# Final expert's output and closing sums: evacuation of the down-projection PSUM bank, the scatter-by-matmul onto the token totals, and the post-FFN norm and gate

A Trainium2 kernel in raw Bass, reviewed for correctness before it was run.

## The reference

~~~python
import jax
import jax.numpy as jnp
from jax import lax
import numpy as np
D_MODEL = 1024
BATCH = 1
SEQ = 128
DEPTH = 1
DEC_BATCH = 1
DEC_SEQ = 512
PAST_LEN = 128
GRID_W = 64
HEAD_DIM = 64
N_HEADS_A = D_MODEL // 2 // HEAD_DIM
N_KV_A = N_HEADS_A // 4
N_HEADS_B = D_MODEL // 2 // HEAD_DIM
N_KV_B = N_HEADS_B // 4
Q_A_W = N_HEADS_A * HEAD_DIM
KV_A_W = N_KV_A * HEAD_DIM
Q_B_W = N_HEADS_B * HEAD_DIM
KV_B_W = N_KV_B * HEAD_DIM
IN_W = Q_A_W + 2 * KV_A_W + Q_B_W + 2 * KV_B_W
MIX_W = Q_A_W + Q_B_W
BLOCK = 128
WINDOW = 128
ROPE_THETA = 10000.0
N_EXPERTS = 16
CAPACITY_FACTOR = 2
D_FF_EXPERT = D_MODEL
N_MOD = 6
EPS = 1e-6
NEG_INF = -1e30
kernel_name = 'hybrid_dit_prefix_gqa_swa_ec_moe_step'
def rms_norm(x, g):
    xf = x.astype(jnp.float32)
    y = xf * lax.rsqrt(jnp.mean(xf * xf, axis=-1, keepdims=True) + EPS)
    return y.astype(x.dtype) * g
def _rope_1d(x, pos):
    half = x.shape[-1] // 2
    freqs = ROPE_THETA ** (-jnp.arange(half, dtype=jnp.float32) / half)
    ang = pos[:, None] * freqs[None, :]
    cos = jnp.cos(ang)[:, None, :].astype(x.dtype)
    sin = jnp.sin(ang)[:, None, :].astype(x.dtype)
    x1, x2 = x[..., :half], x[..., half:]
    return jnp.concatenate([x1 * cos - x2 * sin, x2 * cos + x1 * sin], axis=-1)
def rope_2d(x, rows, cols):
    half = x.shape[-1] // 2
    return jnp.concatenate([_rope_1d(x[..., :half], rows), _rope_1d(x[..., half:], cols)], axis=-1)
def grid_positions(n_tokens):
    rows_n = n_tokens // GRID_W
    rows = jnp.repeat(jnp.arange(rows_n, dtype=jnp.float32), GRID_W)
    cols = jnp.tile(jnp.arange(GRID_W, dtype=jnp.float32), rows_n)
    return rows, cols
def softmax_with_sink(s, sink):
    m = jnp.maximum(jnp.max(s, axis=-1, keepdims=True), sink)
    e = jnp.exp(s - m)
    return e / (jnp.sum(e, axis=-1, keepdims=True) + jnp.exp(sink - m))
def modulation(cond, w_ada, b_ada):
    m = jnp.einsum('btd,dk->btk', jax.nn.silu(cond), w_ada) + b_ada
    return jnp.split(m, N_MOD, axis=-1)
def modulate(x, g, shift, scale):
    return rms_norm(x, g) * (1.0 + scale) + shift
def attn_projections(h, w_in, g_qa, g_ka):
    B, T, _ = h.shape
    p = jnp.einsum('btd,dk->btk', h, w_in)
    c1 = Q_A_W
    c2 = c1 + KV_A_W
    c3 = c2 + KV_A_W
    c4 = c3 + Q_B_W
    c5 = c4 + KV_B_W
    qa, ka, va, qb, kb, vb = jnp.split(p, [c1, c2, c3, c4, c5], axis=-1)
    heads = lambda t: t.reshape(B, T, -1, HEAD_DIM)
    qa = rms_norm(heads(qa), g_qa)
    ka = rms_norm(heads(ka), g_ka)
    return qa, ka, heads(va), heads(qb), heads(kb), heads(vb)
def blocked_gqa(q, k, v, sink=None):
    B, T, H, d = q.shape
    KV = k.shape[2]
    G = H // KV
    nb = T // BLOCK
    scale = d ** -0.5
    qb = q.reshape(B, nb, BLOCK, KV, G, d).transpose(1, 0, 2, 3, 4, 5)
    sink_f = None if sink is None else sink.astype(jnp.float32).reshape(1, KV, G, 1, 1)
    def one_block(q_blk):
        s = jnp.einsum('bqkgd,bskd->bkgqs', q_blk, k, preferred_element_type=jnp.float32) * scale
        p = jax.nn.softmax(s, axis=-1) if sink_f is None else softmax_with_sink(s, sink_f)
        return jnp.einsum('bkgqs,bskd->bqkgd', p.astype(v.dtype), v)
    o = lax.map(one_block, qb)
    return o.transpose(1, 0, 2, 3, 4, 5).reshape(B, T, H * d)
def windowed_gqa_with_ctx(q, k, v, k_ctx, v_ctx, sink):
    B, T, H, d = q.shape
    KV = k.shape[2]
    G = H // KV
    P = k_ctx.shape[1]
    nb = T // BLOCK
    scale = d ** -0.5
    pad = ((0, 0), (BLOCK, BLOCK), (0, 0), (0, 0))
    kp = jnp.pad(k, pad).reshape(B, nb + 2, BLOCK, KV, d)
    vp = jnp.pad(v, pad).reshape(B, nb + 2, BLOCK, KV, d)
    kb = jnp.concatenate([kp[:, :nb], kp[:, 1:nb + 1], kp[:, 2:]], axis=2)
    vb = jnp.concatenate([vp[:, :nb], vp[:, 1:nb + 1], vp[:, 2:]], axis=2)
    qb = q.reshape(B, nb, BLOCK, KV, G, d)
    s_loc = jnp.einsum('bnqkgd,bnskd->bnkgqs', qb, kb, preferred_element_type=jnp.float32) * scale
    blk = jnp.arange(nb)[:, None] * BLOCK
    qpos = blk + jnp.arange(BLOCK)[None, :]
    kpos = blk - BLOCK + jnp.arange(3 * BLOCK)[None, :]
    diff = kpos[:, None, :] - qpos[:, :, None]
    valid = (jnp.abs(diff) <= WINDOW) & (kpos[:, None, :] >= 0) & (kpos[:, None, :] < T)
    s_loc = jnp.where(valid[None, :, None, None, :, :], s_loc, NEG_INF)
    s_ctx = jnp.einsum('bnqkgd,bskd->bnkgqs', qb, k_ctx, preferred_element_type=jnp.float32) * scale
    s = jnp.concatenate([s_ctx, s_loc], axis=-1)
    p = softmax_with_sink(s, sink.astype(jnp.float32).reshape(1, 1, KV, G, 1, 1)).astype(v.dtype)
    o = (jnp.einsum('bnkgqs,bskd->bnqkgd', p[..., :P], v_ctx)
         + jnp.einsum('bnkgqs,bnskd->bnqkgd', p[..., P:], vb))
    return o.reshape(B, T, H * d)
def expert_choice_moe(h, w_router, w_gate, w_up, w_down):
    B, T, D = h.shape
    cap = CAPACITY_FACTOR * T // N_EXPERTS
    logits = jnp.einsum('btd,de->bte', h, w_router, preferred_element_type=jnp.float32)
    aff = jax.nn.softmax(logits, axis=-1)
    g, idx = lax.top_k(jnp.swapaxes(aff, 1, 2), cap)
    xg = jax.vmap(lambda hb, ib: hb[ib])(h, idx)
    a = jnp.einsum('becd,edf->becf', xg, w_gate)
    u = jnp.einsum('becd,edf->becf', xg, w_up)
    y = jnp.einsum('becf,efd->becd', jax.nn.silu(a) * u, w_down) * g[..., None].astype(h.dtype)
    return jax.vmap(lambda yb, ib: jnp.zeros((T, D), yb.dtype).at[ib.reshape(-1)].add(yb.reshape(-1, D)))(y, idx)
def ffn_sublayer(x, shift, scale, gate, g_pre_ffn, w_router, w_gate, w_up, w_down, g_post_ffn):
    h = modulate(x, g_pre_ffn, shift, scale)
    return x + gate * rms_norm(expert_choice_moe(h, w_router, w_gate, w_up, w_down), g_post_ffn)
def context_layer(x, c_ctx, w_ada, b_ada, g_pre_attn, w_in, g_qa, g_ka, sink_b, w_out,
                  g_post_attn, g_pre_ffn, w_router, w_gate, w_up, w_down, g_post_ffn):
    sh1, sc1, gt1, sh2, sc2, gt2 = modulation(c_ctx[None, None, :], w_ada, b_ada)
    h = modulate(x, g_pre_attn, sh1, sc1)
    qa, ka, va, qb, kb, vb = attn_projections(h, w_in, g_qa, g_ka)
    oa = blocked_gqa(qa, ka, va)
    ob = blocked_gqa(qb, kb, vb, sink_b)
    o = jnp.einsum('btk,kd->btd', jnp.concatenate([oa, ob], axis=-1), w_out)
    x = x + gt1 * rms_norm(o, g_post_attn)
    x = ffn_sublayer(x, sh2, sc2, gt2, g_pre_ffn, w_router, w_gate, w_up, w_down, g_post_ffn)
    return x, ka, va, kb, vb
def latent_layer(x, c, k_a_ctx, v_a_ctx, k_b_ctx, v_b_ctx, rows, cols, w_ada, b_ada, g_pre_attn,
                 w_in, g_qa, g_ka, sink_b, w_out, g_post_attn, g_pre_ffn, w_router, w_gate,
                 w_up, w_down, g_post_ffn):
    sh1, sc1, gt1, sh2, sc2, gt2 = modulation(c[:, None, :], w_ada, b_ada)
    h = modulate(x, g_pre_attn, sh1, sc1)
    qa, ka, va, qb, kb, vb = attn_projections(h, w_in, g_qa, g_ka)
    qa, ka = rope_2d(qa, rows, cols), rope_2d(ka, rows, cols)
    qb, kb = rope_2d(qb, rows, cols), rope_2d(kb, rows, cols)
    oa = blocked_gqa(qa, jnp.concatenate([k_a_ctx, ka], axis=1), jnp.concatenate([v_a_ctx, va], axis=1))
    ob = windowed_gqa_with_ctx(qb, kb, vb, k_b_ctx, v_b_ctx, sink_b)
    o = jnp.einsum('btk,kd->btd', jnp.concatenate([oa, ob], axis=-1), w_out)
    x = x + gt1 * rms_norm(o, g_post_attn)
    return ffn_sublayer(x, sh2, sc2, gt2, g_pre_ffn, w_router, w_gate, w_up, w_down, g_post_ffn)
def setup_inputs(seed: int = 0) -> dict:
    key = jax.random.key(seed)
    ks = jax.random.split(key, 24)
    f32 = jnp.float32
    def nrm(k, shape, scale=1.0):
        return jax.random.normal(k, shape, f32) * scale
    def gain(k, shape):
        return 1.0 + 0.05 * jax.random.normal(k, shape, f32)
    return {
        'x_prompt': nrm(ks[0], (BATCH, SEQ, D_MODEL)),
        'x_sample': nrm(ks[1], (DEC_BATCH, DEC_SEQ, D_MODEL)),
        'cache_a_k': nrm(ks[2], (DEC_BATCH, DEPTH, PAST_LEN, N_KV_A, HEAD_DIM)),
        'cache_a_v': nrm(ks[3], (DEC_BATCH, DEPTH, PAST_LEN, N_KV_A, HEAD_DIM)),
        'cache_b_k': nrm(ks[4], (DEC_BATCH, DEPTH, PAST_LEN, N_KV_B, HEAD_DIM)),
        'cache_b_v': nrm(ks[5], (DEC_BATCH, DEPTH, PAST_LEN, N_KV_B, HEAD_DIM)),
        'c': nrm(ks[6], (DEC_BATCH, D_MODEL)),
        'c_ctx': nrm(ks[7], (D_MODEL,)),
        'w_ada': nrm(ks[8], (DEPTH, D_MODEL, N_MOD * D_MODEL), 0.5 * D_MODEL ** -0.5),
        'b_ada': nrm(ks[9], (DEPTH, N_MOD * D_MODEL), 0.02),
        'g_pre_attn': gain(ks[10], (DEPTH, D_MODEL)),
        'w_in': nrm(ks[11], (DEPTH, D_MODEL, IN_W), D_MODEL ** -0.5),
        'g_qa': gain(ks[12], (DEPTH, HEAD_DIM)),
        'g_ka': gain(ks[13], (DEPTH, HEAD_DIM)),
        'sink_b': nrm(ks[14], (DEPTH, N_HEADS_B), 0.5),
        'w_out': nrm(ks[15], (DEPTH, MIX_W, D_MODEL), MIX_W ** -0.5),
        'g_post_attn': gain(ks[16], (DEPTH, D_MODEL)),
        'g_pre_ffn': gain(ks[17], (DEPTH, D_MODEL)),
        'w_router': nrm(ks[18], (DEPTH, D_MODEL, N_EXPERTS), D_MODEL ** -0.5),
        'w_gate': nrm(ks[19], (DEPTH, N_EXPERTS, D_MODEL, D_FF_EXPERT), D_MODEL ** -0.5),
        'w_up': nrm(ks[20], (DEPTH, N_EXPERTS, D_MODEL, D_FF_EXPERT), D_MODEL ** -0.5),
        'w_down': nrm(ks[21], (DEPTH, N_EXPERTS, D_FF_EXPERT, D_MODEL), D_FF_EXPERT ** -0.5),
        'g_post_ffn': gain(ks[22], (DEPTH, D_MODEL)),
    }
def reference(x_prompt, x_sample, cache_a_k, cache_a_v, cache_b_k, cache_b_v, c, c_ctx,
              w_ada, b_ada, g_pre_attn, w_in, g_qa, g_ka, sink_b, w_out, g_post_attn,
              g_pre_ffn, w_router, w_gate, w_up, w_down, g_post_ffn):
    rows, cols = grid_positions(x_sample.shape[1])
    y_prompt = x_prompt
    y_sample = x_sample
    ak_list, av_list, bk_list, bv_list = [], [], [], []
    for l in range(DEPTH):
        y_prompt, ka, va, kb, vb = context_layer(
            y_prompt, c_ctx, w_ada[l], b_ada[l], g_pre_attn[l], w_in[l], g_qa[l], g_ka[l],
            sink_b[l], w_out[l], g_post_attn[l], g_pre_ffn[l], w_router[l], w_gate[l],
            w_up[l], w_down[l], g_post_ffn[l])
        ak_list.append(ka)
        av_list.append(va)
        bk_list.append(kb)
        bv_list.append(vb)
        y_sample = latent_layer(
            y_sample, c, cache_a_k[:, l], cache_a_v[:, l], cache_b_k[:, l], cache_b_v[:, l],
            rows, cols, w_ada[l], b_ada[l], g_pre_attn[l], w_in[l], g_qa[l], g_ka[l],
            sink_b[l], w_out[l], g_post_attn[l], g_pre_ffn[l], w_router[l], w_gate[l],
            w_up[l], w_down[l], g_post_ffn[l])
    new_a_k = jnp.stack(ak_list, axis=1)
    new_a_v = jnp.stack(av_list, axis=1)
    new_b_k = jnp.stack(bk_list, axis=1)
    new_b_v = jnp.stack(bv_list, axis=1)
    return (y_prompt, y_sample, new_a_k, new_a_v, new_b_k, new_b_v)
_drawn_inputs = setup_inputs
def setup_inputs(seed=0):
    import zlib
    import numpy as np
    out = dict(_drawn_inputs(seed))
    spreads = {}
    factors = {'g_qa': 3.173, 'sink_b': 8.0, 'g_post_ffn': 4.092}
    for name, (base, spread) in spreads.items():
        noise = np.random.default_rng([zlib.crc32(name.encode()), seed]).standard_normal(out[name].shape)
        drawn = base * np.exp(spread * noise) if base else spread * noise
        out[name] = jnp.asarray(drawn.astype(out[name].dtype))
    for name, factor in factors.items():
        out[name] = (out[name] * factor).astype(out[name].dtype)
    return out
~~~

## The kernel before

This version failed with a data race:

~~~text
PsumBankConflict: PSUM bank conflict (core 0): DVE READ(ps) and the earlier Activation READ(ps) both use PSUM bank 3, partitions 0-31, and nothing orders them: the earlier instruction is Activation instruction #422 and engine DVE is only synchronized with Activation instructions through #421. Two engines may not access one 2048-byte PSUM bank within the same 32-partition quadrant at the same time, reads included and whether or not their bytes overlap (here partitions 0-127 on Activation and 0-127 on DVE): the bank is one single-ported RAM per partition and the hardware does not arbitrate. On trn2 the NEFF runs to completion and NRT reports TRAINIUM_NC_ERROR_TYPE_PSUM_COLLISION (NRT_EXEC_COMPLETED_WITH_ERR, code 1004), a colliding read can return corrupted data and a colliding Activation or DVE write is mostly dropped; measured for every pairing of a PE write, an Activation read or write and a DVE read or write in one block, clean across quadrants and across banks. Order the two with a semaphore wait, or put them on different banks. (neuron-cc's scheduler fences such pairs, in a pass concourse does not run; Tile serializes the accesses to each PSUM bank.)
Prior Instruction I-4018 : ACT Activation wait:S[down_b]>=16 out=[dt.float32@reg1_set+3840:[[5120, 128], [1, 256]]] in=[dt.float32@ps_set+1536:[[4096, 128], [1, 256]], 0, 1, 0] func=ActivationFunctionType.Copy  update:S[y_copied_l]++1
[cut]
~~~

Parts that the change does not touch are left out, as marked.

~~~python
from contextlib import ExitStack
import numpy as np
import concourse.bass as bass
from concourse import mybir
F32 = mybir.dt.float32
F32R = mybir.dt.float32r
I32 = mybir.dt.int32
U32 = mybir.dt.uint32
ALU = mybir.AluOpType
ACT = mybir.ActivationFunctionType
AX = mybir.AxisListType
P = 128
D = 1024
KC = D // P
CTX = 128
LAT = 512
TILES = (CTX + LAT) // P
LT = LAT // P
TOK = CTX + LAT
DH = 64
HEADS = 8
PAIRS = HEADS // 2
E = 16
CAP_L = 2 * LAT // E
CAP_C = 2 * CTX // E
CPAD = 32
HALF = D // 2
QUART = D // 4
N_MOD = 6
EPS = 1e-6
SLOTS = 6
UNIT = 4096
NEG = -1e30
CTX_ROWS = 4 * CTX + 4 * (CPAD - CAP_C)
UNITS = ([("ada", m, h) for m in (0, 1) for h in (0, 1)] + [("win", 0, 0), ("win", 1, 0)]
         + [("ada", m, h) for m in (2, 3) for h in (0, 1)] + [("ada", 4, 0), ("win", 2, 0)]
         + [("ada", 4, 1), ("ada", 5, 0), ("ada", 5, 1)] + [("wout", 0, h) for h in (0, 1)])
UNIT_SLOT = [1, 2, 3, 4, 5, 0, 2, 3, 4, 2, 3, 5, 4, 2, 3, 4, 5]
ADA_AFTER = {2: 2, 5: 3, 8: 4, 11: 5}
COLS = {0: 0, 1: 1, 3: 2, 4: 3}
OUT_ORDER = [1, 2, 3, 4, 0]
HEAD_UNITS = ([(0, h, t) for t in range(TILES) for h in range(HEADS)]
              + [(1, h, t) for t in OUT_ORDER for h in range(HEADS)])
A_UNITS = TILES * HEADS
SUM_BANKS = {0: (0, 6, 1), 1: (5, 7, 1), 2: (0, 2, 1), 3: (2, 8, 5), 4: (3, 5, 1)}
SUMMED_BY_PE = (2, 3, 4)
# ... lines 47 to 50 left out
KEY_AT = {-1: 2 * P, 0: 0, 1: P, 2: 3 * P, 3: 4 * P}
WINDOWS = {1: [0, 1, -1], 2: [0, 1, -1, 2], 3: [1, -1, 2, 3], 4: [-1, 2, 3]}
# ... lines 53 to 65 left out
def build(nc, A, out):
    ctx = ExitStack()
    with ctx:
        def sb(name, n, dt=F32):
            return ctx.enter_context(nc.sbuf_tensor(name, [P, n], dt))
# ... lines 71 to 74 left out
        def sem(name):
            return ctx.enter_context(nc.semaphore(name))
        def dram(name, shape):
            return nc.dram_tensor(name, shape, F32, kind="Internal").ap()
# ... lines 79 to 162 left out
        aT_c = reg1[:, 3584:3840].rearrange("p (j q s) -> p j q s", j=2, q=4)
        y_l, y_c = reg1[:, 3840:4352], reg1[:, 4352:4608]
        squares = ring[:, 0:D]
        number_l, number_c = ring[:, D:D + LAT], ring[:, D + LAT:D + TOK]
# ... lines 167 to 172 left out
        ps = ctx.enter_context(nc.psum_tensor("ps", [P, 8, 512], F32))
# ... lines 174 to 237 left out
        xe_turned, xe_scaled, xe_ready = sem("xe_turned"), sem("xe_scaled"), sem("xe_ready")
        gate_a, gate_b, up_a, up_b, down_a, down_b = (sem(n) for n in (
            "gate_a", "gate_b", "up_a", "up_b", "down_a", "down_b"))
        up_c, silu_done = sem("up_c"), sem("silu_done")
        act_l_ready, act_l_turned = sem("act_l_ready"), sem("act_l_turned")
# ... lines 243 to 246 left out
        numbered, last_rows, put_on_ready = sem("numbered"), sem("last_rows"), sem("put_on_ready")
        down_c, y_copied_l, y_copied_c = sem("down_c"), sem("y_copied_l"), sem("y_copied_c")
        put_on, f_added, f_gated, f_ready = sem("put_on"), sem("f_added"), sem("f_gated"), sem("f_ready")
        stored = sem("stored")
        dve_step, held_ops = sem("dve_step"), sem("held_ops")
        N_EARLY = 6
        N_CONSTS = 17
        LOADS = [sum((2 if UNITS[v][:2] == ("win", 0) else 1) for v in range(len(UNITS)) if slot_of(v) == s)
# ... lines 255 to 257 left out
        def _(sp):
# ... lines 259 to 316 left out
            def refill(e, kind, odd=False):
                used = ((gate_a, gate_b), (up_a, up_b), (down_a, down_b))[kind]
                for half in (0, 1):
                    sp.wait_ge(used[half], e - 1 if kind == 0 else e)
# ... lines 321 to 345 left out
        def _(pe):
# ... lines 347 to 584 left out
            G, U, GC, Y, YC, TX, TC, TA = (ps[:, b, :] for b in range(8))
# ... lines 586 to 616 left out
                        last = pe.matmul(o[32 * q:32 * q + 32, :], x[:, c % 2, c // 2, :],
                                         w[:, j, q * QUART:(q + 1) * QUART], start=(c == 0), stop=(c == KC - 1))
                return last
            pe.wait_ge(rows_ready, 1)
            pe.wait_ge(gate_ready, 8)
            turn_rows(0)
            def gate_product(pair, odd, half):
                gate_in(half, pair, odd)
                s = SLOTS * odd + half
                product_c(s, GC[:, 0:QUART], xT_c[odd])
                product_l(s, G, xT_l[odd]).then_inc((gate_a, gate_b)[half], 1)
            def expert(e, odd, following, final=False):
                weight_in(2, e)
                pe.wait_ge(silu_done, e * 2 + 2)
                product_c(2, GC[:, QUART:], xT_c[odd])
                product_l(2, U, xT_l[odd]).then_inc(up_a, 1)
                if not final:
                    turn_rows(e + 1)
                weight_in(3, e)
                product_c(3, GC[:, QUART:], xT_c[odd]).then_inc(up_c, 1)
                product_l(3, U, xT_l[odd]).then_inc(up_b, 1)
                pe.wait_ge(act_c_ready, e + 1)
                if following:
                    pe.wait_ge(xe_ready, e + 2)
                    gate_product(*following, 0)
                for j in range(2):
                    last = pe.transpose(TC[:, QUART + j * P:QUART + (j + 1) * P], a_c[:, j * P:(j + 1) * P],
                                        ident[:, :])
                last.then_inc(act_c_turned, 1)
                pe.wait_ge(act_l_ready, e + 1)
                for j in range(4):
                    last = pe.transpose(TA[:, j * P:(j + 1) * P], a_l[:, j * P:(j + 1) * P], ident[:, :])
                last.then_inc(act_l_turned, 1)
                if following:
                    gate_product(*following, 1)
                pe.wait_ge(y_ready, e + 1)
                weight_in(4, e)
                pe.wait_ge(actT_c_ready, e + 1)
                product_c(4, YC[:, 0:QUART], aT_c)
                if final:
                    weight_in(5, e)
                    product_c(5, YC[:, 0:QUART], aT_c).then_inc(down_c, 1)
                    pe.wait_ge(actT_l_ready, e + 1)
                    product_l(4, Y, aT_l).then_inc(down_a, 1)
                    product_l(5, Y, aT_l).then_inc(down_b, 1)
                    return
                pe.wait_ge(actT_l_ready, e + 1)
                product_l(4, Y, aT_l).then_inc(down_a, 1)
                weight_in(5, e)
                product_c(5, YC[:, 0:QUART], aT_c)
                product_l(5, Y, aT_l).then_inc(down_b, 1)
            pe.wait_ge(xe_ready, 1)
            gate_product(0, 0, 0)
            gate_product(0, 0, 1)
            with pe.Fori(0, E // 2 - 1) as pair:
                expert(pair * 2, 0, (pair, 1))
                expert(pair * 2 + 1, 1, (pair + 1, 0))
            expert(E - 2, 0, (E // 2 - 1, 1))
            expert(E - 1, 1, None, final=True)
            def total_onto(t, n):
                pe.wait_ge(sum_in[t], 16)
                pe.matmul(sums_at(t)[:, n, :], ident[:, :], total[:, t, n * HALF:(n + 1) * HALF], start=True, stop=False)
            def last_onto(t):
                for n in (0, 1):
                    last = pe.matmul(sums_at(t)[:, n, :], put_on_l[64 * n:64 * n + 64, (t - 1) * P:t * P],
                                     y_l[64 * n:64 * n + 64, :], start=t not in SUMMED_BY_PE, stop=True)
                last.then_inc(put_on, 1)
            pe.wait_ge(put_on_ready, 1)
            pe.wait_ge(y_copied_c, 1)
            pe.wait_ge(silu_done, 2 * E)
            pe.wait_ge(actT_l_ready, E)
            for q in range(4):
                last = pe.matmul(ps[:, (0, 1, 2, 5)[q], 0:QUART], put_on_c[32 * q:32 * q + 32, :],
                                 y_c[32 * q:32 * q + 32, :], start=True, stop=True)
            last.then_inc(put_on, 1)
            pe.wait_ge(f_added, 1)
            total_onto(2, 0)
            pe.wait_ge(y_copied_l, 2)
            last_onto(1)
            total_onto(2, 1)
            last_onto(2)
            for t in (3, 4):
                total_onto(t, 0)
                total_onto(t, 1)
                last_onto(t)
        @block.scalar
        def _(act):
            n_loads = [0]
            def load(dst, src, **how):
                act.dma_start(dst, src, **how).then_inc(consts_in, 16)
                n_loads[0] += 1
            act.dma_start(ident[:, :], A["identity"]).then_inc(early_in, 16)
            act.dma_start(gpre[:, :], A["g_pre_columns"]).then_inc(early_in, 16)
            b_rows = A["b_ada"][0].rearrange("(m q n) -> q m n", m=N_MOD, q=4)
            act.wait_ge(bias_cleared, 1)
            for q in range(4):
                act.dma_start(modq[32 * q:32 * q + 2, :, :], b_rows[q:q + 1].to_broadcast([2, N_MOD, QUART]))\
                    .then_inc(early_in, 16)
            act.wait_ge(cond_in, 16)
            act.wait_ge(silu_cleared, 1)
            act.activation(silu[:, :, 0:2], cvec[:, :].rearrange("p (c k) -> p k c", c=2), ACT.Silu).then_inc(silu_ready, 1)
            for t in range(TILES):
                act.wait_ge(x_loaded[t], 16)
                act.activation(xn[:, t, :], x_in[:, t, :], ACT.Square, accum_out=ss1[:, t:t + 1]).then_inc(x_squared, 1)
            for t in range(TILES):
                act.wait_ge(x_rstd, t + 1)
                act.activation(x_in[:, t, :], x_in[:, t, :], ACT.Identity, scale=rs1[:, t:t + 1]).then_inc(x_normed, 1)
            for c in range(KC):
                act.wait_ge(xt_done, c + 1)
                act.activation(hT[:, c, 0:P], ps[:, 5 + c % 2, 0:P], ACT.Copy).then_inc(htc_raw, 1)
            load(cache[:, 0:P], A["cache_a_k"][0, 0].rearrange("t h d -> t (h d)"))
            load(cache[:, P:2 * P], A["cache_a_v"][0, 0].rearrange("t h d -> t (h d)"))
            load(cache[:, 2 * P:3 * P], A["cache_b_k"][0, 0].rearrange("t h d -> t (h d)"))
            load(cache[:, 3 * P:4 * P], A["cache_b_v"][0, 0].rearrange("t h d -> t (h d)"))
            load(gqk[:, 0:DH], A["g_qa"].to_broadcast([P, DH]))
            load(gqk[:, DH:2 * DH], A["g_ka"].to_broadcast([P, DH]))
            load(rope[:, :, :, :].rearrange("p a t d -> p (a t) d"),
                 A["rope_tables"].rearrange("a (t p) d -> p (a t) d", p=P))
            load(sink[:, :], A["sink_b"].to_broadcast([P, HEADS]))
            load(wr[:, :].rearrange("p (c e) -> p c e", e=E), A["w_router"][0].rearrange("(c p) e -> p c e", p=P))
            for n, name in enumerate(("g_post_attn", "g_post_ffn")):
                rows = A[name].rearrange("a (q n) -> q a n", q=4)
                for q in range(4):
                    load(gpost[32 * q:32 * q + 32, n * QUART:(n + 1) * QUART], rows[q].to_broadcast([32, QUART]))
            assert n_loads[0] == N_CONSTS
            act.wait_ge(modcol_ready, 2)
            for c in range(KC):
                act.wait_ge(htc_raw, c + 1)
                act.activation(hT[:, c, 0:P], hT[:, c, 0:P], ACT.Identity, bias=cmod[:, 0, 0, c:c + 1],
                               scale=cmod[:, 1, 0, c:c + 1]).then_inc(htc_ready, 1)
            def high_part(k):
                if k == 0:
                    act.wait_ge(consts_in, 16 * N_CONSTS)
                else:
                    act.wait_ge(rot_ready, k)
                if k >= 2:
                    act.wait_ge(qk_turned, k - 1)
                for src, dst in part_sources(k):
                    last = act.activation(dst[:, 0].bitcast(F32R), src, ACT.Copy)
                last.then_inc(high_ready, 1)
            def first_half_out(k):
                act.wait_ge(qk_turned, k + 1)
                bank = ps[:, (5 if k % 2 else 2), :].rearrange("p (b n) -> p b n", b=4)
                s, t = divmod(k - 1, TILES)
                if k == 0 or s == 0:
                    at = KEY_AT[-1] if k == 0 else (TOK if t == 0 else KEY_AT[t - 1])
                    dst = kT[0][:, :, at:at + P]
                else:
                    if k == TILES + 1:
                        act.wait_ge(added_l, 16)
                        act.wait_ge(added_c, 16)
                        act.wait_ge(pad_cleared, 16)
                    dst = qT[s - 1][:, 0:4, t * P:(t + 1) * P]
                act.activation(dst, bank, ACT.Copy).then_inc(qkT_act, 1)
            for i in range(3 * TILES):
                s, t = divmod(i, TILES)
# ... lines 773 to 779 left out
                if s < 2:
# ... lines 781 to 783 left out
                    act.activation(sq[:, 0:n], ps[:, i % 2, 0:n], ACT.Square).then_inc(sq_ready, 1)
                act.activation(dst, ps[:, i % 2, :], ACT.Copy).then_inc(nat_ready, 1)
                high_part(i)
                if i >= 1:
# ... lines 788 to 808 left out
            def copy_gate(n, r):
# ... lines 810 to 812 left out
                act.activation(gate_rows[:, cond, half * HALF:(half + 1) * HALF], ps[:, bank, :],
                               ACT.Copy).then_inc(gate_ready, 1)
            def square_out(o):
                t = OUT_ORDER[o]
# ... lines 817 to 828 left out
                t = OUT_ORDER[o]
                act.wait_ge(xn_ready, o + 1)
                if t == 0:
                    act.dma_start(rows_c[0:4 * CTX].rearrange("(p q) n -> p (q n)", q=4), xn[:, 0, :]).then_inc(rows_stored, 16)
                else:
                    act.dma_start(rows_l[2 * (t - 1) * P:2 * t * P].rearrange("(p q) n -> p (q n)", q=2),
                                  xn[:, t, :]).then_inc(rows_stored, 16)
            def copy_pT(u):
                g, h, t = HEAD_UNITS[u]
                act.wait_ge(probs_turned, u + 1)
                k = u // 2
                if k >= 2:
                    act.wait_ge(pv_done, k - 1)
                n = key_count(g, t)
                act.activation(pT[:, k % 2, u % 2, 0:n], two[2][:, 0:n], ACT.Copy).then_inc(pT_ready, 1)
            exponentials(0)
            for u in range(n_units):
                if u:
                    copy_pT(u - 1)
                if u + 1 < n_units:
                    exponentials(u + 1)
                if u == 0:
                    first_half_out(3 * TILES)
                o, j = divmod(u - A_UNITS, HEADS)
                if o >= 2 and j in (0, 2, 3, 4):
                    {0: square_out, 2: square_x1, 3: normalise_x1, 4: store_rows}[j](o - 2)
                if o == 0 and j < 4:
                    copy_gate(0, j)
            copy_pT(n_units - 1)
            for step in (square_out, square_x1, normalise_x1, store_rows):
                step(3)
            square_out(4)
            act.wait_ge(logits_ready, 1)
            act.activation(expl[:, 1:, :], logit[:, 1:, :], ACT.Exp).then_inc(logits_exp, 1)
            square_x1(4)
            normalise_x1(4)
            store_rows(4)
            for half in (0, 1):
                act.wait_ge(xn_turned, 2 * TILES - 1 + half)
                for c in range(4):
                    k = 4 * half + c
                    last = act.activation(h2T[:, k, 0:P], out_at(4)[:, half, c * P:(c + 1) * P], ACT.Identity,
                                          bias=cmod[:, 2, 0, k:k + 1], scale=cmod[:, 3, 0, k:k + 1])
                last.then_inc(h2_ready, 1)
            act.wait_ge(logits_ready, 2)
            act.activation(expl[:, 0, :], logit[:, 0, :], ACT.Exp).then_inc(logits_exp, 1)
            for r in range(4):
                copy_gate(1, r)
            def silu_gate(e):
                act.wait_ge(gate_b, e + 1)
                act.activation(s_c, ps[:, 2, 0:QUART], ACT.Silu).then_inc(silu_done, 1)
                act.activation(s_l, ps[:, 0, :], ACT.Silu).then_inc(silu_done, 1)
            def copy_turned(e):
                act.wait_ge(act_c_turned, e + 1)
                act.activation(aT_c.rearrange("p j q s -> p (j q s)"), ps[:, 6, QUART:], ACT.Copy).then_inc(actT_c_ready, 1)
                act.wait_ge(act_l_turned, e + 1)
                act.activation(aT_l.rearrange("p j h s -> p (j h s)"), ps[:, 7, :], ACT.Copy).then_inc(actT_l_ready, 1)
            silu_gate(0)
            with act.Fori(0, E - 1) as e:
                copy_turned(e)
                silu_gate(e + 1)
            copy_turned(E - 1)
            act.wait_ge(added_l, 16 * E)
            act.wait_ge(added_c, 16 * E)
            act.wait_ge(down_c, 1)
            act.activation(y_c, ps[:, 4, 0:QUART], ACT.Copy).then_inc(y_copied_c, 1)
            def square_sum(t):
                if t in SUMMED_BY_PE:
                    act.wait_ge(put_on, t + 1)
                    src = sums_at(t)
                else:
                    act.wait_ge(f_added, t + 1)
                    src = total[:, t, :].rearrange("p (a n) -> p a n", a=2)
                act.activation(squares.rearrange("p (a n) -> p a n", a=2), src, ACT.Square, scale=1.0 / 32.0,
                               accum_out=ssf[:, t:t + 1]).then_inc(f_squared, 1)
            square_sum(0)
            act.wait_ge(down_b, E)
            act.activation(y_l[:, 0:QUART], ps[:, 3, 0:QUART], ACT.Copy).then_inc(y_copied_l, 1)
            for t in range(1, TILES):
                square_sum(t)
        @block.vector
        def _(dve):
            chain = [0]
            def link(ins):
                ins.then_inc(dve_step, 1)
                chain[0] += 1
                dve.wait_ge(dve_step, chain[0])
            dve.memset(mod[:, :], 0.0).then_inc(bias_cleared, 1)
            dve.memset(mhalf[:, :], -0.5).then_inc(mhalf_set, 1)
            dve.memset(silu.rearrange("p c m -> p (c m)"), 0.0).then_inc(silu_cleared, 1)
            for t in range(TILES):
                dve.wait_ge(x_squared, t + 1)
                dve.tensor_scalar(ms1[:, t:t + 1], ss1[:, t:t + 1], 1.0 / D, EPS, ALU.mult, ALU.add).then_inc(x_mean, 1)
            for c in range(KC):
                dve.wait_ge(xt_done, c + 1)
                dve.tensor_copy(hT[:, c, P:TOK], ps[:, 2 + c % 2, :]).then_inc(ht_raw, 1)
            dve.wait_ge(early_in, 16 * N_EARLY)
            cols = ps[:, 7, 0:2 * P].rearrange("p (j q r) -> p q j r", j=2, q=4)
            def columns(m):
                n = COLS[m]
                dve.wait_ge(modcol_done, n + 1)
                for cond in (0, 1):
                    dst = cmod[:, n, cond, :].rearrange("p (q j) -> p q j", j=2)
                    if n % 2 == 0:
                        last = dve.tensor_copy(dst, cols[:, :, :, cond])
                    else:
                        g = gpre[:, (n // 2) * KC:(n // 2 + 1) * KC].rearrange("p (q j) -> p q j", j=2)
                        last = dve.scalar_tensor_tensor(dst, cols[:, :, :, cond], 1.0, g, ALU.add, ALU.mult)
                last.then_inc(modcol_ready, 1)
            dve.wait_ge(ada_done, 1)
            dve.tensor_tensor(modq[:, 0, :], ps[:, 4, 0:QUART], modq[:, 0, :], ALU.add).then_inc(mod_ready, 1)
            columns(0)
            dve.wait_ge(ada_done, 2)
            dve.tensor_tensor(modq[:, 1, :], ps[:, 4, 0:QUART], modq[:, 1, :], ALU.add).then_inc(mod_ready, 1)
            columns(1)
            dve.wait_ge(modcol_ready, 2)
            for c in range(KC):
                dve.wait_ge(ht_raw, c + 1)
                dve.tensor_scalar(hT[:, c, P:TOK], hT[:, c, P:TOK], cmod[:, 1, 1, c:c + 1], cmod[:, 0, 1, c:c + 1],
                                  ALU.mult, ALU.add).then_inc(ht_ready, 1)
            dve.wait_ge(consts_in, 16 * N_CONSTS)
            link(dve.tensor_scalar(nsink[:, :], sink[:, :], -1.0, None, ALU.mult))
            gq = gqk[:, 0:DH]
            gq_swap = gq.rearrange("p (a b d) -> p a b d", a=2, b=2)
            for t in range(LT):
                dve.tensor_tensor(ropeq[:, 0, t, :], rope[:, 0, t, :], gq, ALU.mult)
                for b in (0, 1):
                    last = dve.tensor_tensor(ropeq[:, 1, t, :].rearrange("p (a b d) -> p a b d", a=2, b=2)[:, :, b, :],
                                             rope[:, 1, t, :].rearrange("p (a b d) -> p a b d", a=2, b=2)[:, :, b, :],
                                             gq_swap[:, :, 1 - b, :], ALU.mult)
            link(last)
            def rotate(dst, src, heads, tables, t):
                n = heads * DH
                direct = rot2[:, 0:n].rearrange("p (h d) -> p h d", d=DH)
                crossed = rot3[:, 0:n].rearrange("p (h d) -> p h d", d=DH)
                by_pair = "p (h a b d) -> p h a b d"
                cos = tables[:, 0, t, :].unsqueeze(1).to_broadcast([P, heads, DH])
                dve.tensor_tensor(direct, src.rearrange("p (h d) -> p h d", d=DH), cos, ALU.mult)
                for b in (0, 1):
                    sin = tables[:, 1, t, :].rearrange("p (a b d) -> p a b d", a=2, b=2)[:, :, b, :]
                    last = dve.tensor_tensor(rot3[:, 0:n].rearrange(by_pair, a=2, b=2, d=16)[:, :, :, b, :],
                                             src.rearrange(by_pair, a=2, b=2, d=16)[:, :, :, 1 - b, :],
                                             sin.unsqueeze(1).to_broadcast([P, heads, 2, 16]), ALU.mult)
                link(last)
                return dve.tensor_tensor(dst, direct, crossed, ALU.add)
            def low_part(k):
                dve.wait_ge(high_ready, k + 1)
                for src, dst in part_sources(k):
                    last = dve.tensor_tensor(dst[:, 1].bitcast(F32R), src, dst[:, 0], ALU.subtract)
                last.then_inc(split_ready, 1)
            def qk_out(k):
                dve.wait_ge(qk_turned, k + 1)
                bank = ps[:, (6 if k % 2 else 3), :].rearrange("p (b n) -> p b n", b=4)
                s, t = divmod(k - 1, TILES)
                if k == 0 or s == 0:
# ... lines 984 to 1191 left out
            for q in range(4):
                o = q * CPAD
                dve.tensor_scalar(lists[:, 2, o:o + CAP_C], idxf_c, 4.0, float(q), ALU.mult, ALU.add)
                last = dve.tensor_copy(lists[:, 3, o:o + CAP_C], vals_c)
            last.then_inc(lists_ready, 1)
            dve.wait_ge(lists_turned, 1)
            turned = ps[:, 7, 0:4 * E].rearrange("p (a e) -> p a e", a=4)
            dve.tensor_copy(row_l[:, 0:E], turned[:, 0, :])
            dve.tensor_copy(g_l, turned[:, 1, :]).then_inc(y_ready, 1)
            dve.tensor_copy(row_c[:, 0:E], turned[:, 2, :])
            dve.tensor_copy(g_c, turned[:, 3, :]).then_inc(rows_ready, 1)
            def modulate(n, odd):
                dve.wait_ge(xe_turned, n + 1)
                tx = ps[:, 5, :].rearrange("p (j h s) -> p j h s", j=4, h=2)
                tc = ps[:, 6, 0:QUART].rearrange("p (j q s) -> p j q s", j=2, q=4)
                by_l = [cmod[:, m, 1, :].rearrange("p (h j) -> p j h", h=2).unsqueeze(3).to_broadcast([P, 4, 2, CAP_L])
                        for m in (2, 3)]
                by_c = [cmod[:, m, 0, :].rearrange("p (q j) -> p j q", q=4).unsqueeze(3).to_broadcast([P, 2, 4, CPAD])
                        for m in (2, 3)]
                dve.tensor_tensor(xT_l[odd], tx, by_l[1], ALU.mult)
                dve.tensor_tensor(xT_c[odd], tc, by_c[1], ALU.mult).then_inc(xe_scaled, 1)
                dve.wait_ge(xe_scaled, n + 1)
                dve.tensor_tensor(xT_l[odd], xT_l[odd], by_l[0], ALU.add)
                dve.tensor_tensor(xT_c[odd], xT_c[odd], by_c[0], ALU.add).then_inc(xe_ready, 1)
            def activations(e):
                dve.wait_ge(up_c, e + 1)
                dve.wait_ge(silu_done, e * 2 + 2)
                dve.tensor_tensor(a_c, s_c, ps[:, 2, QUART:], ALU.mult).then_inc(act_c_ready, 1)
                dve.wait_ge(up_b, e + 1)
                dve.tensor_tensor(a_l, s_l, ps[:, 1, :], ALU.mult).then_inc(act_l_ready, 1)
            def weigh(e):
                dve.wait_ge(down_b, e + 1)
                dve.wait_ge(added_l, e * 16 + 16)
                dve.wait_ge(added_c, e * 16 + 16)
                dve.tensor_scalar(y_l, ps[:, 3, :], g_l[:, bass.ds(e, 1)], None, ALU.mult)
                dve.tensor_scalar(y_c, ps[:, 4, 0:QUART], g_c[:, bass.ds(e, 1)], None, ALU.mult).then_inc(y_ready, 1)
            modulate(0, 0)
            with dve.Fori(0, E // 2 - 1) as pair:
                for odd in (0, 1):
                    modulate(pair * 2 + odd + 1, 1 - odd)
                    activations(pair * 2 + odd)
                    weigh(pair * 2 + odd)
            modulate(E - 1, 1)
            activations(E - 2)
            weigh(E - 2)
            dve.tensor_copy(last_row_l, row_l[:, E - 1:E])
            dve.tensor_copy(last_row_c, row_c[:, E - 1:E]).then_inc(last_rows, 1)
            dve.wait_ge(last_rows, 1)
            dve.wait_ge(numbered, 6)
            dve.wait_ge(gate_b, E)
            dve.tensor_scalar(put_on_l, number_l, last_row_l, g_l[:, E - 1:E], ALU.is_equal, ALU.mult)
            dve.tensor_scalar(put_on_c, number_c, last_row_c, g_c[:, E - 1:E], ALU.is_equal, ALU.mult)\
                .then_inc(put_on_ready, 1)
            activations(E - 1)
            def gate_sum(t):
                if t in SUMMED_BY_PE:
                    dve.wait_ge(put_on, t + 1)
                    src = sums_at(t)
                else:
                    src = total[:, t, :].rearrange("p (a n) -> p a n", a=2)
                dve.tensor_tensor(gated[:, t, :].rearrange("p (a n) -> p a n", a=2), src,
                                  gate_rows[:, min(t, 1), :].rearrange("p (a n) -> p a n", a=2), ALU.mult)\
                    .then_inc(f_gated, 1)
            def add_x1(t):
                dve.wait_ge(f_rstd, t + 1)
                dve.wait_ge(f_gated, t + 1)
                dve.scalar_tensor_tensor(gated[:, t, :], gated[:, t, :], rsf[:, t:t + 1], xr[:, t, :],
                                         ALU.mult, ALU.add).then_inc(f_ready, 1)
            dve.wait_ge(up_b, E)
            dve.wait_ge(sum_in[0], 16)
            dve.wait_ge(put_on, 1)
            quarters = total[:, 0, :].rearrange("p (q n) -> p q n", q=4)
            dve.tensor_tensor(quarters[:, 0:3], quarters[:, 0:3], ps[:, 0:3, 0:QUART], ALU.add)
            dve.tensor_tensor(quarters[:, 3], quarters[:, 3], ps[:, 5, 0:QUART], ALU.add).then_inc(f_added, 1)
            dve.wait_ge(f_added, 1)
            gate_sum(0)
            add_x1(0)
            dve.wait_ge(down_b, E)
            dve.tensor_copy(y_l[:, QUART:], ps[:, 3, QUART:]).then_inc(y_copied_l, 1)
            dve.wait_ge(sum_in[1], 16)
            dve.wait_ge(put_on, 2)
            halves = total[:, 1, :].rearrange("p (a n) -> p a n", a=2)
            dve.tensor_tensor(halves, halves, sums_at(1), ALU.add).then_inc(f_added, 1)
            dve.wait_ge(f_added, 2)
            gate_sum(1)
            gate_sum(2)
            add_x1(1)
            gate_sum(3)
            add_x1(2)
            gate_sum(4)
            add_x1(3)
            add_x1(4)
        @block.gpsimd
        def _(pool):
            pool.memset(zeros, 0.0).then_inc(zeros_set, 1)
            pool.wait_ge(mhalf_set, 1)
            def root(dst, mean, n, ready, done, count):
                pool.wait_ge(ready, count)
                pool.tensor_tensor(dst, mean, mhalf[:, 0:n], ALU.pow).then_inc(done, 1)
            for t in range(TILES):
                root(rs1[:, t:t + 1], ms1[:, t:t + 1], 1, x_mean, x_rstd, t + 1)
            pool.wait_ge(proj_done, 1)
            pool.wait_ge(zeros_set, 1)
            pool.dma_start(sum_l.rearrange("(p a) (b n) -> p (a b) n", p=P, n=QUART),
                           zeros.unsqueeze(1).to_broadcast([P, 16, QUART])).then_inc(added_l, 16)
            pool.dma_start(sum_c.rearrange("(p a) n -> p a n", p=64),
                           zeros[0:64].unsqueeze(1).to_broadcast([64, CTX_ROWS // 64, QUART])).then_inc(added_c, 16)
            pool.dma_start(rows_c[4 * CTX:CTX_ROWS], zeros[0:CTX_ROWS - 4 * CTX]).then_inc(pad_cleared, 16)
            for i in range(2 * TILES):
                heads = 2 if i < TILES else HEADS
                root(rsh[:, 0:heads], msh[:, 0:heads], heads, head_mean, head_rstd, i + 1)
            for o, t in enumerate(OUT_ORDER):
                root(rso[:, t:t + 1], mso[:, t:t + 1], 1, o_mean, o_rstd, o + 1)
                root(rs2[:, t:t + 1], ms2[:, t:t + 1], 1, x1_mean, x1_rstd, o + 1)
            pool.wait_ge(scores_done, len(HEAD_UNITS))
            pool.iota(lists[:, 2, :].rearrange("e (q r) -> e q r", q=4)[:, :, CAP_C:], [[CPAD - CAP_C, 4], [1, CPAD - CAP_C]],
                      base=4 * CTX, channel_multiplier=0, allow_small_or_imprecise_dtypes=True).then_inc(pad_set, 1)
            pool.memset(lists[:, 3, :].rearrange("e (q r) -> e q r", q=4)[:, :, CAP_C:], 0.0).then_inc(pad_set, 1)
            pool.memset(kt[:, 1800:1840].bitcast(I32), 0).then_inc(pad_set, 1)
            def hold(pool):
                pool.tensor_tensor(held, mhalf[:, 0:1], mhalf[:, 1:2], ALU.add).then_inc(held_ops, 1)
            def gather(n):
                pool.tensor_copy(get_l, row_l[:, bass.ds(n, 1)])
                pool.tensor_copy(get_c, row_c[:, bass.ds(n, 1)]).then_inc(get_copied, 1)
                pool.wait_ge(get_copied, n + 1)
                hold(pool)
                pool.indirect_dma_start(xg_l, None, rows_l, bass.IndirectOffsetOnAxis(ap=get_l, axis=0))\
                    .then_inc(gathered_l, 16)
                pool.indirect_dma_start(xg_c, None, rows_c, bass.IndirectOffsetOnAxis(ap=get_c, axis=0))\
                    .then_inc(gathered_c, 16)
            pool.wait_ge(rows_ready, 1)
            pool.wait_ge(rows_stored, 16 * TILES)
            pool.wait_ge(pad_cleared, 16)
            gather(0)
            pool.wait_ge(xe_turned, 1)
            gather(1)
            def scatter(e):
                pool.wait_ge(added_l, e * 16 + 16)
                pool.wait_ge(added_c, e * 16 + 16)
                pool.tensor_copy(put_l, row_l[:, bass.ds(e, 1)])
                pool.tensor_copy(put_c, row_c[:, bass.ds(e, 1)]).then_inc(put_copied, 1)
                pool.wait_ge(put_copied, e + 1)
                pool.wait_ge(y_ready, e + 2)
                hold(pool)
                pool.indirect_dma_start(sum_l, bass.IndirectOffsetOnAxis(ap=put_l, axis=0), y_l, None,
                                        compute_op=ALU.add).then_inc(added_l, 16)
                pool.indirect_dma_start(sum_c, bass.IndirectOffsetOnAxis(ap=put_c, axis=0), y_c, None,
                                        compute_op=ALU.add).then_inc(added_c, 16)
            with pool.Fori(0, E - 2) as e:
                pool.wait_ge(xe_turned, e + 2)
                gather(e + 2)
                scatter(e)
            scatter(E - 2)
            pool.wait_ge(gate_b, E - 1)
            pool.wait_ge(held_ops, 2 * E - 1)
            for h in (0, 1):
# ... lines 1348 to 1357 left out
_INS = ["x_prompt", "x_sample", "cache_a_k", "cache_a_v", "cache_b_k", "cache_b_v", "w_ada", "b_ada",
        "w_in", "g_qa", "g_ka", "sink_b", "w_out", "g_post_attn", "w_router", "w_gate",
        "w_up", "w_down", "g_post_ffn"]
_OUTS = [(1, CTX, D), (1, LAT, D)] + [(1, 1, CTX, 2, DH)] * 4
GRID_W = 64
ROPE_THETA = 10000.0
# ... lines 1364 to 1384 left out
def kernel(**inputs):
# ... lines 1386 to 1390 left out
    for name, a in {**given, **column_layouts(inputs), **shape_constants()}.items():
        arrays[f"in_{name}"] = a
        handles[name] = nc.dram_tensor(f"in_{name}", a.shape, mybir.dt.from_np(a.dtype), kind="ExternalInput").ap()
    outs = [nc.dram_tensor(f"out_{i}", s, F32, kind="ExternalOutput").ap() for i, s in enumerate(_OUTS)]
# ... lines 1395 to 1398 left out
~~~

## The change

The last expert's result is not sent through the accumulating DMA. It is copied out of PSUM and added to the token totals by matmuls with one-hot, gate-weighted matrices. The change gives the whole copy of the latent output bank to the scalar engine, so one engine reads that bank, and the tensor engine waits for a single increment of `y_copied_l`. The totals of tiles 2 to 4 are then formed in PSUM, where the scalar engine squares them for the norm while the vector engine multiplies them by the gate rows.

~~~diff
--- before.py
+++ after.py
@@ -690,9 +690,9 @@
                                  y_c[32 * q:32 * q + 32, :], start=True, stop=True)
             last.then_inc(put_on, 1)
             pe.wait_ge(f_added, 1)
             total_onto(2, 0)
-            pe.wait_ge(y_copied_l, 2)
+            pe.wait_ge(y_copied_l, 1)
             last_onto(1)
             total_onto(2, 1)
             last_onto(2)
             for t in (3, 4):
@@ -902,9 +902,9 @@
                 act.activation(squares.rearrange("p (a n) -> p a n", a=2), src, ACT.Square, scale=1.0 / 32.0,
                                accum_out=ssf[:, t:t + 1]).then_inc(f_squared, 1)
             square_sum(0)
             act.wait_ge(down_b, E)
-            act.activation(y_l[:, 0:QUART], ps[:, 3, 0:QUART], ACT.Copy).then_inc(y_copied_l, 1)
+            act.activation(y_l, ps[:, 3, :], ACT.Copy).then_inc(y_copied_l, 1)
             for t in range(1, TILES):
                 square_sum(t)
         @block.vector
         def _(dve):
@@ -1265,10 +1265,8 @@
             dve.tensor_tensor(quarters[:, 3], quarters[:, 3], ps[:, 5, 0:QUART], ALU.add).then_inc(f_added, 1)
             dve.wait_ge(f_added, 1)
             gate_sum(0)
             add_x1(0)
-            dve.wait_ge(down_b, E)
-            dve.tensor_copy(y_l[:, QUART:], ps[:, 3, QUART:]).then_inc(y_copied_l, 1)
             dve.wait_ge(sum_in[1], 16)
             dve.wait_ge(put_on, 2)
             halves = total[:, 1, :].rearrange("p (a n) -> p a n", a=2)
             dve.tensor_tensor(halves, halves, sums_at(1), ALU.add).then_inc(f_added, 1)
~~~

## The check

The check is the build for the chip, then a run in the instruction-level simulator with its race detector on. The run must end, and the outputs must be finite and agree with the reference within bounds. The ways it can end:

A. it passes
B. a data race: two accesses to the same memory (SBUF, PSUM or DRAM) that nothing orders, a PSUM bank conflict among them
C. a semaphore race: a wait that different increments can meet, or an increment or clear that is not ordered with a wait and can change what the wait sees
D. deadlock or hang: instructions wait on each other for ever, whether the build finds the cycle, the simulator stops, or the run times out
E. NaN or inf turns up in an output or on the way
F. wrong values: finite, but they differ from the reference by more than the check allows
G. a read of memory that was never written or still holds another tile's data, or an access out of bounds
H. the build refuses the kernel: no space, an operand or instruction that the hardware rules do not allow, or a check of the builder such as low-precision accumulation
I. the chip stops the program with an error

## The review, before the run

**The changed copy, bank 3.** PE writes it in `product_l(4, Y, aT_l)` and `product_l(5, Y, aT_l).then_inc(down_b, 1)`. ACT waits `down_b` at E and copies all 512 columns to `y_l` (`reg1[:, 3840:4352]`, also 512). DVE's last earlier read of bank 3 is `weigh(E - 2)`, which PE waits for through `y_ready`. PE next writes bank 3 in `total_onto(4, 0)`, after `pe.wait_ge(y_copied_l, 1)`. The reported pair is gone.

**Counts.** In the code shown, `y_copied_l` has one increment and one wait for 1. `put_on` rises to 1 for the context rows, then 2, 3, 4, 5 for tiles 1 to 4, which matches `t + 1`. `f_added` reaches 2, both from DVE.

**Reuse of `y_l`.** ACT waits `added_l` at 16·E, which is the zero fill plus 15 scatters. No scatter still reads `y_l` when ACT overwrites it.

**DVE's dropped `down_b` wait.** DVE's next PSUM read is `sums_at(1)` behind `put_on` 2. PE gives that only after `y_copied_l`, hence after `down_b`. Safe.

**Banks that PE takes over.**
- The context matmuls use banks 0, 1, 2 and 5. They follow `silu_done` 2E and `put_on_ready`, while DVE's last read of bank 1, `activations(E - 1)`, needs a closer look: `put_on_ready` is issued before it. PE's own `actT_l_ready` E closes this, because ACT gives it only after the turned product of `act_l_ready` E.
- DVE frees 0, 1, 2 and 5 through `f_added` 1.
- Banks 6 and 7 are freed by `actT_l_ready` E, and bank 4 by `y_copied_c`.

**Accumulation.** Tiles 2 to 4 start with `total_onto` (`start=True`) and continue with `start=False`, in banks that no other open group shares. Tile 1 uses `start=True` in `last_onto`. Sound.

**Readers of the finished sums.** This place deserves the least trust. Read as slices, `SUM_BANKS` puts tile 2 in banks 0 and 1, tile 3 in 2 and 7, and tile 4 in 3 and 4. Each has two readers on different engines:
- ACT, `square_sum(t)`: `act.wait_ge(put_on, t + 1)`, then a Square over `sums_at(t)`.
- DVE, `gate_sum(t)`: `dve.wait_ge(put_on, t + 1)`, then a `tensor_tensor` over the same `sums_at(t)`.

Both wait for the same PE increment and neither waits for the other. The PSUM page of the Trainium skill counts a ScalarE read against a VectorE read of one bank and quadrant as a collision. The earlier report was also read against read.

A hidden order was sought for t = 2. Before `gate_sum(2)`, DVE has waited `f_added` 2, its own semaphore, and `put_on` 3. Through PE's `y_copied_l`, that carries ACT's progress only up to the `y_l` copy. `square_sum(2)` is two activations later.

In the other direction, ACT's `f_added` 2 covers DVE up to the `halves` addition, and `gate_sum(2)` comes later. `f_squared` does not order them, since its effect reaches DVE as `f_rstd`, and only `add_x1` waits for that. `add_x1(1)` comes after `gate_sum(2)` and asks for 2, which belongs to tile 1.

Tiles 3 and 4 have the same gap. `gate_sum(3)` follows `f_rstd` 2 and `gate_sum(4)` follows `f_rstd` 3, each short of that tile's square.

The two reads are likely to overlap in time too. After `f_added` 2, each engine does one 1024-element pass for tile 1, then meets `put_on` 3. The old run stopped at bank 3 before reaching these reads, so its report says nothing in their favour.

A cure makes `gate_sum(t)` for t in `SUMMED_BY_PE` wait `f_squared` at `t + 1`, at the cost of overlap.

**Numerics and layout.** `scale=1.0 / 32.0` squared gives 1/1024, the mean over D. Shapes agree on both sides of the changed copy.

A 4%, B 91%, C 1%, D 1%, E 0.5%, F 1%, G 0.5%, H 0.5%, I 0.5%

Forecast: B

## The result

The version failed with a data race.

~~~text
PsumBankConflict: PSUM bank conflict (core 0): Activation READ(ps) and the earlier DVE READ(ps) both use PSUM bank 0, partitions 0-31, and nothing orders them: the earlier instruction is DVE instruction #863 and engine Activation is only synchronized with DVE instructions through #861. Two engines may not access one 2048-byte PSUM bank within the same 32-partition quadrant at the same time, reads included and whether or not their bytes overlap (here partitions 0-127 on DVE and 0-127 on Activation): the bank is one single-ported RAM per partition and the hardware does not arbitrate. On trn2 the NEFF runs to completion and NRT reports TRAINIUM_NC_ERROR_TYPE_PSUM_COLLISION (NRT_EXEC_COMPLETED_WITH_ERR, code 1004), a colliding read can return corrupted data and a colliding Activation or DVE write is mostly dropped; measured for every pairing of a PE write, an Activation read or write and a DVE read or write in one block, clean across quadrants and across banks. Order the two with a semaphore wait, or put them on different banks. (neuron-cc's scheduler fences such pairs, in a pass concourse does not run; Tile serializes the accesses to each PSUM bank.)
Prior Instruction I-5627 : DVE TensorTensor wait:S[put_on]>=3 out=[dt.float32@ring_set+10240:[[24576, 128], [1, 1024]]] in=[dt.float32@ps_set:[[4096, 128], [1, 1024]], dt.float32@reg2_qt_set+9216:[[10240, 128], [1, 1024]]] op=AluOpType.mult  update:S[f_gated]++1
Current Instruction I-4022 : ACT Activation wait:S[put_on]>=3 out=[dt.float32@ring_set:[[24576, 128], [1, 1024]], dt.float32@small_set+97:[[160, 128], [1, 1]]] in=[dt.float32@ps_set:[[4096, 128], [1, 1024]], 0, 0.03125, 0] func=ActivationFunctionType.Square  update:S[f_squared]++1
~~~

## The repair

A later version passed the same check. Against the failing version:

~~~diff
--- before.py
+++ after.py
@@ -156,21 +156,21 @@
         put_l, put_c = kt[:, 1874:1875].bitcast(I32), kt[:, 1875:1876].bitcast(I32)
         xg_l, xg_c = reg1[:, 0:512], reg1[:, 512:768]
         xT_l = [v.rearrange("p (j h s) -> p j h s", j=4, h=2) for v in (reg1[:, 768:1280], kt[:, 2048:2560])]
         xT_c = [v.rearrange("p (j q s) -> p j q s", j=2, q=4) for v in (reg1[:, 1280:1536], kt[:, 2560:2816])]
         s_l, s_c = reg1[:, 1536:2048], reg1[:, 2048:2304]
         a_l, a_c = reg1[:, 2304:2816], reg1[:, 2816:3072]
         aT_l = reg1[:, 3072:3584].rearrange("p (j h s) -> p j h s", j=4, h=2)
         aT_c = reg1[:, 3584:3840].rearrange("p (j q s) -> p j q s", j=2, q=4)
         y_l, y_c = reg1[:, 3840:4352], reg1[:, 4352:4608]
-        squares = ring[:, 0:D]
-        number_l, number_c = ring[:, D:D + LAT], ring[:, D + LAT:D + TOK]
-        put_on_l, put_on_c = ring[:, UNIT:UNIT + LAT], ring[:, UNIT + LAT:UNIT + TOK]
+        squares = ring[:, 2 * D:2 * UNIT].rearrange("p (t d) -> p t d", d=D)
+        number_l, number_c = ring[:, 0:LAT], ring[:, LAT:TOK]
+        put_on_l, put_on_c = ring[:, D:D + LAT], ring[:, D + LAT:D + TOK]
         last_row_l, last_row_c = kt[:, 1880:1881], kt[:, 1881:1882]
         gated = ring[:, 2 * UNIT:2 * UNIT + TILES * D].rearrange("p (t d) -> p t d", t=TILES)
         zeros = qt[:, 0:QUART]
         rows_l, rows_c = dram("rows_l", [2 * LAT, HALF]), dram("rows_c", [CTX_ROWS, QUART])
         sum_l, sum_c = dram("sum_l", [2 * LAT, HALF]), dram("sum_c", [CTX_ROWS, QUART])
         ps = ctx.enter_context(nc.psum_tensor("ps", [P, 8, 512], F32))
         flat = ps[:, :, :].rearrange("p b n -> p (b n)")
         def out_at(o):
             return ps[:, 5:7, :] if o % 2 else ps[:, 2:4, :]
@@ -889,23 +889,25 @@
                 silu_gate(e + 1)
             copy_turned(E - 1)
             act.wait_ge(added_l, 16 * E)
             act.wait_ge(added_c, 16 * E)
             act.wait_ge(down_c, 1)
             act.activation(y_c, ps[:, 4, 0:QUART], ACT.Copy).then_inc(y_copied_c, 1)
             def square_sum(t):
                 if t in SUMMED_BY_PE:
                     act.wait_ge(put_on, t + 1)
+                    if t < TILES - 1:
+                        act.wait_ge(f_gated, t + 1)
                     src = sums_at(t)
                 else:
                     act.wait_ge(f_added, t + 1)
                     src = total[:, t, :].rearrange("p (a n) -> p a n", a=2)
-                act.activation(squares.rearrange("p (a n) -> p a n", a=2), src, ACT.Square, scale=1.0 / 32.0,
+                act.activation(squares[:, t, :].rearrange("p (a n) -> p a n", a=2), src, ACT.Square, scale=1.0 / 32.0,
                                accum_out=ssf[:, t:t + 1]).then_inc(f_squared, 1)
             square_sum(0)
             act.wait_ge(down_b, E)
             act.activation(y_l, ps[:, 3, :], ACT.Copy).then_inc(y_copied_l, 1)
             for t in range(1, TILES):
                 square_sum(t)
         @block.vector
         def _(dve):
             chain = [0]
@@ -1240,18 +1242,20 @@
             dve.wait_ge(numbered, 6)
             dve.wait_ge(gate_b, E)
             dve.tensor_scalar(put_on_l, number_l, last_row_l, g_l[:, E - 1:E], ALU.is_equal, ALU.mult)
             dve.tensor_scalar(put_on_c, number_c, last_row_c, g_c[:, E - 1:E], ALU.is_equal, ALU.mult)\
                 .then_inc(put_on_ready, 1)
             activations(E - 1)
             def gate_sum(t):
                 if t in SUMMED_BY_PE:
                     dve.wait_ge(put_on, t + 1)
+                    if t == TILES - 1:
+                        dve.wait_ge(f_squared, TILES)
                     src = sums_at(t)
                 else:
                     src = total[:, t, :].rearrange("p (a n) -> p a n", a=2)
                 dve.tensor_tensor(gated[:, t, :].rearrange("p (a n) -> p a n", a=2), src,
                                   gate_rows[:, min(t, 1), :].rearrange("p (a n) -> p a n", a=2), ALU.mult)\
                     .then_inc(f_gated, 1)
             def add_x1(t):
                 dve.wait_ge(f_rstd, t + 1)
                 dve.wait_ge(f_gated, t + 1)
@@ -1270,20 +1274,20 @@
             dve.wait_ge(put_on, 2)
             halves = total[:, 1, :].rearrange("p (a n) -> p a n", a=2)
             dve.tensor_tensor(halves, halves, sums_at(1), ALU.add).then_inc(f_added, 1)
             dve.wait_ge(f_added, 2)
             gate_sum(1)
             gate_sum(2)
             add_x1(1)
             gate_sum(3)
             add_x1(2)
+            add_x1(3)
             gate_sum(4)
-            add_x1(3)
             add_x1(4)
         @block.gpsimd
         def _(pool):
             pool.memset(zeros, 0.0).then_inc(zeros_set, 1)
             pool.wait_ge(mhalf_set, 1)
             def root(dst, mean, n, ready, done, count):
                 pool.wait_ge(ready, count)
                 pool.tensor_tensor(dst, mean, mhalf[:, 0:n], ALU.pow).then_inc(done, 1)
             for t in range(TILES):
~~~

## Which parts matter

Each of these was run through the same check:

- the repair without its part at lines 1279 to 1280 (from `gate_sum(4)`) of the failing version: passed the check
- only the part of the repair at lines 165 to 167 (from `squares = ring[:, 0:D]`) of the failing version: was refused by the build ("ValueError: Input dims and shape must have the same length. input_dims = [["p"], ["a", "n"]], input_shape = [128, 6, 1024] /   line 1393, in kernel: build(nc, handles, outs) /   line 702, in build: @block.scalar")
- only the part of the repair at lines 898 to 898 (from `src = sums_at(t)`) of the failing version: failed with a data race ("RaceCondition: Single-core race (core 0) / WRITE(ring) without proper synchronization with prior op WRITE(ring) which is Activation instruction #423, but this WRITE is only synchronized with Activation instructions through #422. / Prior Instruction I-4020 : ACT Activation wait:S[f_added]>=2 out=[dt.float32@ring_set:[[24576, 128], [1, 1024]], dt.float32@small_set+96:[[160, 128], [1, 1]]] in=[dt.float32@reg2_qt_set+1024:[[10240, 128], [1, 1024]], 0, 0.03125, 0] func=ActivationFunctionType.Square  update:S[f_squared]++1")
- only the part of the repair at lines 902 to 902 (from `act.activation(squares.rearrange("p (a n) -> p a n", a=2), src, ACT.Sq`) of the failing version: was refused by the build ("IndexError: too many indices for AP: access pattern is 2-dimensional, but 3 were indexed /   line 1393, in kernel: build(nc, handles, outs) /   line 702, in build: @block.scalar")
- the repair without its part at lines 165 to 167 (from `squares = ring[:, 0:D]`) of the failing version: was refused by the build ("IndexError: too many indices for AP: access pattern is 2-dimensional, but 3 were indexed /   line 1397, in kernel: build(nc, handles, outs) /   line 702, in build: @block.scalar")
- the repair without its part at lines 902 to 902 (from `act.activation(squares.rearrange("p (a n) -> p a n", a=2), src, ACT.Sq`) of the failing version: was refused by the build ("ValueError: Input dims and shape must have the same length. input_dims = [["p"], ["a", "n"]], input_shape = [128, 6, 1024] /   line 1397, in kernel: build(nc, handles, outs) /   line 702, in build: @block.scalar")

## Why

**The fault.** `square_sum(t)` on ACT and `gate_sum(t)` on DVE both read `sums_at(t)` for t in `SUMMED_BY_PE`. Each opens with a wait for `put_on` at `t + 1`, and neither waits for the other. Both instructions in the tool's message carry `wait:S[put_on]>=3` and read `ps_set` from offset 0 over 1024 columns, which is banks 0 and 1. Both belong to t = 2: DVE writes `ring_set+10240` = 2·4096 + 2·1024, which is `gated[:, 2, :]`, and ACT writes `small_set+97`, one past the +96 of the `f_added>=2` square.

The instruction numbers fit. ACT's latest word from DVE is `f_added` 2, given by the `halves` addition. In DVE order that addition, `gate_sum(1)` and `gate_sum(2)` are consecutive, so #861, #862 and #863. ACT is ordered after #861 and collides with #863.

The edit did not create this pair. Both functions read the same in the earlier version, whose run stopped at bank 3. The edit did remove the bank 3 conflict, and the repair keeps that edit.

**What removes it.**
- `if t < TILES - 1: act.wait_ge(f_gated, t + 1)` makes ACT read tiles 2 and 3 after DVE has finished. `gate_sum` runs in order 0 to 4, so `f_gated` at `t + 1` means that tile's DVE read is complete.
- `if t == TILES - 1: dve.wait_ge(f_squared, TILES)` reverses the order for tile 4. No cycle arises: `square_sum(4)` waits for no `gate_sum`, and the `gate_sum(2)` and `gate_sum(3)` that ACT waits for come before `gate_sum(4)` on DVE.

These are real orderings and cure the conflict.

**A second race behind it.** With only the ACT wait added, the run failed with `WRITE(ring)` against Activation #423. That prior instruction is `square_sum(1)`, by its `f_added>=2`. Every `square_sum` wrote the same scratch, `ring[:, 0:D]`. ACT's knowledge of itself came back through `y_copied_l`, PE and `put_on`, and ends at #422, the `y_l` copy. The current instruction is not printed, but the next writer is `square_sum(2)`.

The repair gives each tile its own slice, `squares[:, t, :]`, from column 2·D. The declaration and its use must change together: each without the other was refused by the build. Slice 2 then covers columns 4096 to 5119, where `put_on_l` and `put_on_c` lay, so those were moved. They took the old places of `number_l` and `number_c`, and the `number` columns moved to 0.

**What has nothing to do with it.** Moving `add_x1(3)` ahead of `gate_sum(4)` is not needed: the repair without it passed. By the code it only keeps `add_x1(3)` from standing behind the new wait.

**Not settled.** No run drops the tile 4 wait alone or the tile 2 and 3 wait alone, though by the code each pair needs one. No run has both PSUM waits with the single scratch. That the failing version already contained the scratch race follows from the code, but its own run stopped first.

## On a chip

The bank conflict would do harm if the two reads met in time: the PSUM page of the Trainium skill reports a ScalarE read against a VectorE read in one bank and quadrant as a collision, with status 1004 and mostly wrong data for the colliding reads. The scratch race behind it looks harmless to the values, since the code shown never reads `squares` and only `ssf` goes on; nothing shown tests that on a chip.

## The review in hindsight

The review was right, and the deciding step was "Both wait for the same PE increment and neither waits for the other", followed by the search for a hidden order. Its remark that `f_added` 2 covers DVE only up to the `halves` addition is the #861 against #863 of the tool's message.

There is one real flaw. The review checked the PSUM source of `square_sum` but never its destination. The line `squares = ring[:, 0:D]` gives all five calls one buffer, and no wait orders `square_sum(2)` after `square_sum(1)`; the run with only the ACT wait reported an unordered `ring` write after `square_sum(1)`.

So the proposed cure, making `gate_sum(t)` wait `f_squared` at `t + 1`, would by the code order the PSUM reads and leave the scratch race standing; that version was not run.

## What to carry to other kernels

When two engines consume one PSUM result, a common wait on the producer does not order the consumers; look for a semaphore from one consumer to the other, even when both only read. After a first conflict is cured, look for the same pattern in every later tile, because the earlier run stopped before reaching them. Check the throwaway output of a reduction as well as its inputs: a scratch buffer reused by consecutive instructions of one engine, with no wait covering the first, was reported as a race of its own.
